# A change to a kernel

A Trainium2 kernel in raw Bass. Each change is traced through the code before it is run; then its result is given, and at the end why.

## The inputs

From the reference program:

~~~python
D_MODEL = 1024
BATCH = 1
SEQ = 256
DEPTH = 2
HEAD_DIM = 64
D_MIX = D_MODEL
POOL_WIDTH = D_MIX // 4
POOL_WINDOWS = (2, 4, 8, 16)
POOL_GROUP = POOL_WIDTH // len(POOL_WINDOWS)
MOBA_WIDTH = D_MIX // 4
MOBA_HEADS = MOBA_WIDTH // HEAD_DIM
MOBA_BLOCK = 256
MOBA_TOPK = 3
MOBA_QCHUNK = 32
DIL_WIDTH = D_MIX // 4
DIL_HEADS = DIL_WIDTH // HEAD_DIM
DILATIONS = ((128, 1), (512, 4), (2048, 16))
CONV_WIDTH = D_MIX - POOL_WIDTH - MOBA_WIDTH - DIL_WIDTH
CONV_KERNEL = 31
ROPE_THETA = 500000.0
ROPE_DIMS = HEAD_DIM // 4
D_FF = 2816
RMS_EPS = 1e-6
LN_EPS = 1e-5
NEG_INF = -1e30
OFF_POOL = 0
OFF_MOBA = OFF_POOL + POOL_WIDTH
OFF_DIL = OFF_MOBA + 3 * MOBA_WIDTH
OFF_CONV = OFF_DIL + 3 * DIL_WIDTH
D_IN = OFF_CONV + 2 * CONV_WIDTH
GRID_W = 64
CTX_LEN = 256
EPS = 1e-6
NEG_INF_2 = -1e30
MIX_WIDTH = D_MODEL
A_GROUPS = 4
A_CHUNK = 128
A_WIDTH = MIX_WIDTH // 2
A_GDIM = A_WIDTH // A_GROUPS
B_HEADS = 8
B_WIDTH = MIX_WIDTH - A_WIDTH
B_HDIM = B_WIDTH // B_HEADS
def setup_inputs(seed=0):
    out = dict(first_inputs(seed))
    for name, value in second_inputs(seed + 1).items():
        if name != "x":
            out[name + "_2"] = value
    return out
def setup_inputs(seed=0):
    import zlib
    import numpy as np
    out = dict(_drawn_inputs(seed))
    spreads = {}
    factors = {'conv_b': 6.396,
     'conv_ln_b': 8.0,
     'a_b_s_2': 3.235,
     'a_v_g_2': 5.624,
     'b_rpb_2': 6.343,
     'c_q_g_2': 8.0,
     'c_k_g_2': 8.0,
     'conv_b_2': 5.417}
    for name, (base, spread) in spreads.items():
        noise = np.random.default_rng([zlib.crc32(name.encode()), seed]).standard_normal(out[name].shape)
        drawn = base * np.exp(spread * noise) if base else spread * noise
        out[name] = __import__('jax').numpy.asarray(drawn.astype(out[name].dtype))
    for name, factor in factors.items():
        out[name] = (out[name] * factor).astype(out[name].dtype)
    return out
~~~

## The kernel

This version passes the check below. Parts that the changes do not touch are left out, as marked.

~~~python
from contextlib import ExitStack
import numpy as np
import concourse.bass as bass
from concourse import mybir
F = mybir.dt.float32
R = mybir.dt.float32r
I32 = mybir.dt.int32
ACT = mybir.ActivationFunctionType
ALU = mybir.AluOpType
AX = mybir.AxisListType.X
MUL, ADD, SUB = ALU.mult, ALU.add, ALU.subtract
DEPTH = 2
# ... lines 13 to 22 left out
    at, out = 0, {}
# ... lines 24 to 28 left out
    def __init__(self, sem, step):
        self.sem, self.step, self.count, self.at, self.known = sem, step, 0, {}, False
    def tick(self, key):
        self.count += self.step
        self.also(key)
        return self.sem, self.step
    def also(self, key):
        if not self.known:
            self.at[key] = self.count
# ... lines 38 to 70 left out
def program(nc, a, out):
    with ExitStack() as ctx:
        def sb(name, shape, dt=F):
            return ctx.enter_context(nc.sbuf_tensor("s_" + name, shape, dt))
# ... lines 75 to 77 left out
        X = sb("X", [128, 2, 8, 256])
        xh = sb("xh", [128, 8, 512], R)
        xl = sb("xl", [128, 8, 512], R)
        big = sb("big", [128, 11264])
        hh = sb("hh", [128, 2, 512], R)
        hl = sb("hl", [128, 2, 512], R)
        tmp = sb("tmp", [128, 6, 512])
        aux = sb("aux", [128, 2, 512])
# ... lines 86 to 93 left out
        st = sb("st", [128, 8, 16])
# ... lines 95 to 99 left out
        ps = [ctx.enter_context(nc.psum_tensor(f"ps{i}", [128, 512], F)) for i in range(8)]
        signals = []
        def signal(name, step=1):
            signals.append(Signal(ctx.enter_context(nc.semaphore("s_" + name)), step))
            return signals[-1]
        x_in, vec_in, ca_in, pos_in = (signal(n, 16) for n in ("x_in", "vec_in", "ca_in", "pos_in"))
# ... lines 106 to 112 stand in the diff
        half, shifted, y_out, table = (signal(n) for n in ("half", "shifted", "y_out", "table"))
        w_low, x_low, summed, scaled = (signal(n) for n in ("w_low", "x_low", "summed", "scaled"))
        normed, hidden, resid, tapped = (signal(n) for n in ("normed", "hidden", "resid", "tapped"))
        roped, masked, row_max, divided = (signal(n) for n in ("roped", "masked", "row_max", "divided"))
        modulated, angle, centred, mixed = (signal(n) for n in ("modulated", "angle", "centred", "mixed"))
        biased, cleared = (signal(n) for n in ("biased", "cleared"))
        def const(name):
            i, n = ca_at[name]
            return ca[:, i:i + n]
# ... lines 122 to 132 left out
        def pair(ap):
            return ap.rearrange("p (a t) -> p a t", t=256)
        def both(t):
            return t.unsqueeze(1).to_broadcast([128, 2, 256])
        def T(i):
            return tmp[:, i, :]
# ... lines 139 to 142 left out
        order = weight_order()
        unit = {nj: u for u, nj in enumerate(order)}
# ... lines 145 to 174 left out
        before = {("mix", 0): ("ffn1", 0), ("ffn2", 0): ("mix", 0), ("ffn1", 1): ("ffn2", 0), ("mix", 1): ("ffn1", 1),
                  ("ffn2", 1): ("mix", 1), ("final", 0, 0): ("ffn2", 1)}
# ... lines 177 to 182 left out
        qk = {n: big[:, 1084 + 512 * i:1596 + 512 * i] for i, n in enumerate(("qd", "kd", "qm", "km"))}
        vs = {n: big[:, 3132 + 512 * i:3644 + 512 * i].rearrange("p (a f) -> p a f", f=256)
              for i, n in enumerate(("vd", "vm"))}
        U = big[:, 9728:10272].rearrange("p (c t) -> p c t", t=272)
        W1 = big[:, 10272:10816].rearrange("p (c t) -> p c t", t=272)
        W2 = aux[:, :, :].rearrange("p a t -> p (a t)")[:, 0:544].rearrange("p (c t) -> p c t", t=272)
        cos1, sin1 = ropes[:, 0, :], ropes[:, 1, :]
        Qe = big[:, 0:2048].rearrange("p (c t) -> p c t", t=512)
        Ke = big[:, 2048:4096].rearrange("p (c t) -> p c t", t=512)
# ... lines 192 to 197 stand in the diff
        k_places = [big[:, 10240:10752], big[:, 10752:11264], cb[:, 768:1280], cb[:, 1280:1792]]
        fill_bank = {}
        mixer_bank = {x: 6 - n % 2 for n, x in enumerate(
            [("in", 7), ("in", 8), ("in", 0), ("in", 4), ("in", 5), ("rope", "qd"), ("in", 6), ("rope", "kd"), ("fill", 0),
             ("fill", 1), ("in", 1), ("in", 2), ("rope", "qm"), ("in", 3), ("rope", "km"), ("fill", 2), "pool",
             ("fill", 3), ("fill", 4), ("fill", 5), ("fill", 6), "mean", ("fill", 7), "stat", "rs", ("fill", 8)] + [("out", j) for j in range(4)])}
# ... lines 204 to 214 left out
        class Heads:
            def __init__(self, name, heads, E, PT, out_at, sbank, tbank, obank):
                self.name, self.heads, self.E, self.PT, self.out_at = name, heads, E, PT, out_at
                self.sbank, self.tbank, self.obank = sbank, tbank, obank
            def pair_of(self, p):
                return [(2 * p + i, self.heads[2 * p + i]) for i in range(2)]
            def e(self, h, q, W):
                return self.E[h % len(self.E)](q, 0, W)
            def pt(self, h):
                return self.PT[h % 2].rearrange("p (c t) -> p c t", t=256)
            def banks2(self, h):
                return self.heads[h]["W"][1] == 512
            def bank(self, h, q):
                return self.sbank[2 * q + h % 2] if self.banks2(h) else self.sbank[h % 2]
            def score(self, h, q):
                W, off = self.heads[h]["W"][q], 0 if self.banks2(h) else 256 * q
                return ps[self.bank(h, q)][:, off:off + W]
        def mixer_heads(l):
            heads = []
            for kind in "dm":
                for h in range(4):
                    rb, c = 64 * (h % 2), h // 2
                    mk = pair(one("dilated" if kind == "d" else "causal"))
                    heads.append({
# ... lines 239 to 243 left out
                        "k": lambda W, K=qk["k" + kind], rb=rb, c=c: K[rb:rb + 64, 256 * c:256 * c + W],
                        "v": lambda kc, kind=kind, h=h: vs["v" + kind][:, kc, 64 * h:64 * h + 64],
                        "qk_in": [roped[("mix", l), "q" + kind], roped[("mix", l), "k" + kind]],
                        "v_in": [copied[("mix", l), "v" + kind]]})
            return Heads(
                ("mix", l), heads,
# ... lines 250 to 279 stand in the diff
            heads = []
# ... lines 281 to 296 stand in the diff
            def load(*which):
                for name, j in which:
                    u = unit[name, j]
                    if u >= SLOTS:
                        sp.wait_ge(*w_low[u - SLOTS])
                    sp.dma_start(raw[:, u % SLOTS, :], a[name][j]).then_inc(*raw_in[u % SLOTS].tick(u))
            sp.dma_start(X[:, 1, :, :], a["x"]).then_inc(*x_in.tick(0))
            load(*order[0:1])
            sp.dma_start(ca[:, :], a["c_all"]).then_inc(*ca_in.tick(0))
            load(*order[1:3])
            sp.dma_start(ropes[:, 0, :].bitcast(I32), a["pos"]).then_inc(*pos_in.tick(0))
            load(*order[3:4])
            for f in range(2):
                sp.dma_start(ada_buf(f), a["w_ada"][f]).then_inc(*ada_in[f].tick(f))
            load(*order[4:10])
            sp.dma_start(cb[:, 0:c1_n], a["c_one"]).then_inc(*cb_in.tick("one"))
            second = unit["ffn2_gate", 12] + 3
            load(*order[10:second])
            sp.wait_ge(*product[("mix", 1), "out", 3])
            sp.dma_start(cb[:, 0:c2_n], a["c_two"]).then_inc(*cb_in.tick("two"))
# ... lines 317 to 331 stand in the diff
        def tensor(pe):
            freed = {}
            def claim(b):
                if b in freed:
                    pe.wait_ge(*freed[b])
            def mm(o, lhsT, rhs, start, stop):
                return pe.matmul(o, lhsT, rhs, start=start, stop=stop, skip_group_check=True)
# ... lines 339 to 346 left out
            def chunks(u, banks, keys, N, x_waits=None, k_major=False, lo=0, aside={}, at=None, last=True):
# ... lines 348 to 354 left out
                for n, (k, c) in enumerate(steps):
# ... lines 356 to 361 left out
                    off = (256 * c if one_bank else 0) if at is None else at[0]
# ... lines 363 to 368 left out
            def tokens(u, banks, keys, tiles, x_waits=None, together=False, aside={}, last=True, source=None):
# ... lines 370 to 375 left out
                for n, (k, i) in enumerate(steps):
# ... lines 377 to 385 left out
                    W, L = w_cols(u, k, 0, 256)
# ... lines 387 to 417 left out
            def stat(key, t, b, ready):
                pe.wait_ge(*ready)
                claim(b)
                for t_ in range(2):
                    for h in range(2):
                        at = 256 * h + 128 * t_
                        m = mm(ps[b][:, 2 * t_:2 * t_ + 2], T(t)[:, at:at + 128], const("mean1024")[:, 0:2],
                               t_ + h == 0, True)
                m.then_inc(*product.tick((key, "stat")))
                freed[b] = rooted[key]
# ... lines 428 to 543 left out
            def scores(H, p):
                for q in range(2):
                    for h, hd in H.pair_of(p):
                        if H.banks2(h) or q == 0:
                            claim(H.bank(h, q))
                        for w in hd["qk_in"]:
                            pe.wait_ge(*w)
                        mm(H.score(h, q), hd["q"](q), hd["k"](hd["W"][q]), True, True).then_inc(
                            *product.tick((H.name, "s", h, q)))
                        freed[H.bank(h, q)] = (masked if hd["mask"] else exped)[H.name, h, q if H.banks2(h) else 1]
            def turns(H, p):
                for h, hd in H.pair_of(p):
                    for q in range(2):
                        b = H.tbank[q]
                        claim(b)
                        pe.wait_ge(*divided[H.name, h, q])
                        e = H.e(h, q, hd["W"][q])
                        for kc in range(hd["W"][q] // 128):
                            m = pe.transpose(ps[b][:, 128 * kc:128 * kc + 128], e[:, 128 * kc:128 * kc + 128],
                                             const("ident"))
                        m.then_inc(*product.tick((H.name, "t", h, q)))
                        freed[b] = turned[H.name, h, q]
            def values(H, p):
                b = H.obank[p % len(H.obank)]
                claim(b)
                (h0, hd0), (h1, hd1) = H.pair_of(p)
                pe.wait_ge(*turned[H.name, h1, 1])
                for w in hd1["v_in"]:
                    pe.wait_ge(*w)
                nkc = hd0["W"][1] // 128
                for kc in range(nkc):
                    for h, hd in H.pair_of(p):
                        lo = 128 if hd["W"][0] <= 128 * kc else 0
                        r = 64 * (h % 2)
# ... lines 578 to 583 stand in the diff
                g = [0]
                def bank():
                    g[0] += 1
                    return 5 + g[0] % 2
                def project(j, after, x_waits=None, aside={}):
                    b = bank()
                    chunks(unit["w_in", 9 * l + j], [b], [(s, "in", j)], 256, x_waits, x_waits is not None, aside=aside)
                    freed[b] = after
                def rope(n, t):
# ... lines 593 to 595 left out
                    mm(ps[b][:, :], const("rope1"), T(t), True, True).then_inc(*product.tick((s, "rope", n)))
                    freed[b] = roped[s, n, "sin"]
                def value(j, n):
                    b = bank()
                    tokens(unit["w_in", 9 * l + j], [b], [(s, "in", j)], (0, 1))
                    freed[b] = copied[s, n]
# ... lines 602 to 680 left out
            def even():
# ... lines 682 to 714 left out
                project(4, [0, 1], [copied["even", "qk", 4, c] for c in range(2)])
                project(5, [2, 3], [copied["even", "qk", 5, c] for c in range(2)])
                gate(0, 4)
                gate(1, 5)
                project(6, [6, 7], [copied["even", "qk", 6, c] for c in range(2)])
# ... lines 720 to 735 stand in the diff
                out_proj(0, "w_out_ab", (0, 1), waits, {
                    (1, 1): {6: lambda: bound_stat(B[0], 0, 0), 11: lambda: bound_spread(B[0], 0, 2)},
                    (2, 1): {13: lambda: bound_stat(B[0], 1, 1)},
                    (3, 1): {2: lambda: bound_spread(B[0], 1, 3)}})
            def conv_ffn(l, streams, first_banks, first_aside, rotation, down_aside):
# ... lines 741 to 743 left out
                def banks():
                    r[0] += len(streams)
                    return [rotation[n % 8] for n in range(r[0] - len(streams), r[0])]
                for n, q in enumerate(streams):
                    for i in range(2):
                        u = unit["w_up", 22 * l + 11 * i]
                        keys = [(s, "up", i, 0, c) for c in range(len(streams))]
# ... lines 751 to 766 left out
            def odd():
# ... lines 768 to 819 left out
                def step3():
# ... lines 821 to 824 left out
                def step4():
                    turn("q2", 4, 2, 0, 512)
                    scale("q3", 0, 0)
                def step5():
                    turn("q3", 0, 3, 0, 512)
                chunks(u[2], [4], [("odd", "q", 2)], 256, aside={3: step0, 11: step1})
# ... lines 831 to 845 stand in the diff
                ffn("ffn1", l, ("mix", l))
                mixer(l)
# ... lines 848 to 870 left out
        def scalar(act):
# ... lines 872 to 877 left out
            def high_after(u):
                for n in given_to.get(u, ()):
                    high(n)
# ... lines 881 to 969 left out
            def exps(H, p):
                for h, hd in H.pair_of(p):
                    for q in range(2):
                        act.wait_ge(*row_max[H.name, h, q if H.banks2(h) else 1])
                        W, e = hd["W"][q], H.e(h, q, hd["W"][q])
                        if not hd["mask"] and h >= len(H.E):
                            act.wait_ge(*product[H.name, "t", h - len(H.E), 1])
                        c = cols(2 * h + q)
                        act.activation(e, e if hd["mask"] else H.score(h, q), ACT.Exp, bias=c[:, 0:1], scale=hd["scale"],
                                       accum_out=c[:, 2:3]).then_inc(*exped.tick((H.name, h, q)))
            def turned_out(H, p):
                for h, hd in H.pair_of(p):
                    for q in range(2):
                        act.wait_ge(*product[H.name, "t", h, q])
                        if p and q == 0:
                            act.wait_ge(*product[H.name, "o", p - 1])
                        W = hd["W"][q]
                        act.activation(H.pt(h)[:, 0:W // 128, 128 * q:128 * q + 128],
                                       ps[H.tbank[q]][:, 0:W].rearrange("p (c t) -> p c t", t=128),
                                       ACT.Copy).then_inc(*turned.tick((H.name, h, q)))
            def out_high(H, p):
# ... lines 991 to 996 stand in the diff
                g = [0]
                def bank():
                    g[0] += 1
                    return 5 + g[0] % 2
                def step(j, n, t):
                    b = bank()
                    act.wait_ge(*product[s, "in", j])
                    act.activation(T(t), ps[b][:, :], ACT.Copy).then_inc(*copied.tick((s, n)))
                    high_after(unit["w_in", 9 * l + j])
                def value(j, n):
                    b = bank()
                    act.wait_ge(*product[s, "in", j])
                    for t in range(2):
                        act.activation(vs[n][:, t, :], ps[b][:, 256 * t:256 * t + 256], ACT.Copy,
                                       scale=Rc[:, t:t + 1]).then_inc(*copied.tick((s, n)))
                    high_after(unit["w_in", 9 * l + j])
# ... lines 1013 to 1142 left out
            def even():
# ... lines 1144 to 1160 left out
                for j in (2, 3):
                    for n in range(2):
                        act.wait_ge(*product["even", "va", j, n])
                        act.activation(VA[:, 2 * n:2 * n + 2, 256 * (j - 2):256 * (j - 2) + 256],
                                       pair(ps[{0: 4, 1: 0}[n] + j - 2][:, :]), ACT.Gelu_apprx_tanh).then_inc(
                                           *gated.tick(("even", "va", j, n)))
                for j, banks in ((0, (2, 3)), (1, (6, 7))):
                    for c in range(2):
                        act.wait_ge(*product["even", "u", j, c])
                        act.activation(Ue[:, 2 * j + c, :], ps[banks[c]][:, :], ACT.Gelu_apprx_tanh).then_inc(
                            *gated.tick(("even", "u", j, c)))
                high_after(u[1])
                for t in range(4):
                    act.wait_ge(*centred["even", "var", t])
                    act.activation(cols(t)[:, 0:1], cols(t)[:, 7:8], ACT.Sqrt, bias=v("eps6")).then_inc(
                        *rooted.tick(("even", t)))
# ... lines 1177 to 1203 stand in the diff
                bound_bank(B[1], 0, 1, 2)
                high_after(uo[0])
                for j in range(1, 4):
# ... lines 1207 to 1221 left out
            def conv_ffn(l, streams, first_banks, rotation, chain):
# ... lines 1223 to 1227 left out
                def middle(i, j, bs):
                    for c, b in enumerate(bs):
# ... lines 1230 to 1234 left out
                        for k, sl in subs:
                            f = 22 * i + 2 * j + k
                            act.activation(pair(T(t))[:, sl, :], pair(ps[b][:, :])[:, sl, :], ACT.Identity,
                                           bias=v("conv_b_2", 44 * l + f), scale=v("conv_w_2", 132 * l + 44 + f)).then_inc(
# ... lines 1239 to 1270 left out
            def odd():
# ... lines 1272 to 1287 left out
                def root(x, n, at):
                    act.wait_ge(*product["odd", "root", {"k0": "k1", "q0": "q1"}.get(x, x)])
                    act.activation(hcol[:, 16 * n:16 * n + 8], ps[{"q3": 1}.get(x, 6)][:, at:at + 8], ACT.Sqrt,
                                   bias=v("eps6")).then_inc(*rooted.tick(("odd", x)))
# ... lines 1292 to 1306 left out
                for n in range(2):
                    act.wait_ge(*normed["odd", f"k{n}"])
                    act.activation(Ko[:, n, 256:512], T(n)[:, 256:512], ACT.Copy).then_inc(*copied.tick(("odd", "k ctx", n)))
# ... lines 1310 to 1312 left out
                for kv in range(4):
                    act.wait_ge(*roped["odd", "k"])
                    act.wait_ge(*copied["odd", "k ctx", 1])
                    act.activation(k_places[kv][0:64, :], Ko[64 * (kv % 2):64 * (kv % 2) + 64, kv // 2, :],
                                   ACT.Copy).then_inc(*copied.tick(("odd", "k", kv)))
                square("q3", 0, 5, ("odd", "q", 3))
                high_after(u[3])
# ... lines 1320 to 1337 stand in the diff
                    high_after(unit["w_out_c", j])
                bound_root(B, 0, 4)
# ... lines 1340 to 1380 left out
        def vector(dve):
# ... lines 1382 to 1385 left out
            def low_after(u):
                for n in given_to.get(u, ()):
                    low_part(n)
# ... lines 1389 to 1398 left out
                    dve.tensor_scalar(t[:, 128 * t_:128 * t_ + 128], const("ident"), R_[:, 2 + t_:3 + t_], 256.0, MUL,
                                      MUL).then_inc(*scaled.tick((key, "diag")))
# ... lines 1401 to 1419 left out
                    dve.tensor_scalar(T(4)[:, 128 * t:128 * t + 128], const("ident"), Rc[:, t:t + 1], 256.0, MUL,
                                      MUL).then_inc(*scaled.tick((s, "diag")))
# ... lines 1422 to 1507 left out
            def masks(H, p):
                for h, hd in H.pair_of(p):
# ... lines 1510 to 1524 left out
                    for q in range(2):
                        c = cols(2 * h + q)
                        if hd["mask"]:
                            dve.wait_ge(*masked[H.name, h, q])
                            src = H.e(h, q, hd["W"][q])
                        else:
                            dve.wait_ge(*product[H.name, "s", h, q if H.banks2(h) else 1])
                            src = H.score(h, q)
# ... lines 1533 to 1540 left out
            def divide(H, p):
                for h, hd in H.pair_of(p):
                    for q in range(2):
                        c = cols(2 * h + q)
                        dve.wait_ge(*exped[H.name, h, q])
                        dve.reciprocal(c[:, 3:4], c[:, 2:3]).then_inc(*divided.tick((H.name, h, q, "r")))
                    for q in range(2):
                        e, c = H.e(h, q, hd["W"][q]), cols(2 * h + q)
                        dve.wait_ge(*divided[H.name, h, q, "r"])
                        dve.tensor_scalar(e, e, c[:, 3:4], None, MUL).then_inc(*divided.tick((H.name, h, q)))
            def out_low(H, p):
# ... lines 1552 to 1557 stand in the diff
                at = mixer_bank
                dve.wait_ge(*copied[s, "roots"])
                dve.wait_ge(*product[s, "in", 7])
                dve.tensor_tensor(hc[:, :, 30:286], pair(ps[at["in", 7]][:, :]), both(Rb), MUL).then_inc(
                    *mixed.tick((s, "a")))
                low_after(unit["w_in", 9 * l + 7])
                dve.wait_ge(*product[s, "in", 8])
                dve.tensor_tensor(pair(T(4)), pair(ps[at["in", 8]][:, :]), both(Rb), MUL).then_inc(*mixed.tick((s, "g")))
                dve.wait_ge(*copied["sin", 0])
                dve.tensor_tensor(cosR, cos1, Rb, MUL).then_inc(*mixed.tick((s, "cos")))
                dve.tensor_tensor(sinR, sin1, Rb, MUL).then_inc(*mixed.tick((s, "sin")))
# ... lines 1569 to 1579 left out
                def conv(n):
                    for k, c in taps[:n]:
                        wk = v("conv_w", 62 * l + 2 * k + c)
                        src = hc[:, c, k:k + 256]
# ... lines 1584 to 1609 left out
                        window((g, "sum"), dve.tensor_tensor(dst[:, :, lo:272], src[:, :, lo:272],
                                                             src[:, :, lo - sh:272 - sh], ADD))
# ... lines 1612 to 1745 left out
            def even():
# ... lines 1747 to 1770 left out
                for t in range(4):
                    src, c = VA[:, t, :], cols(t)
# ... lines 1773 to 1780 left out
                    dve.tensor_scalar(src, src, c[:, 6:7], c[:, 1:2], SUB, MUL).then_inc(*centred.tick(("even", "y", t)))
                    dve.wait_ge(*centred["even", "y", t])
                    dve.tensor_tensor(src, src, two("a_v_g"), MUL).then_inc(*centred.tick(("even", t)))
                bs = two("a_b_s").rearrange("p (g i) -> p g i", g=4)
                low_after(u[1])
                for g, b in ((0, 4), (1, 5), (2, 0), (3, 3)):
# ... lines 1787 to 1790 left out
                    dve.tensor_tensor(t.rearrange("p (n i) -> p n i", i=128),
                                      ps[b][:, :].rearrange("p (n i) -> p n i", i=128),
                                      bs[:, g, :].unsqueeze(1).to_broadcast([128, 4, 128]), ADD).then_inc(
                                          *mixed.tick(("even", "gate", g)))
# ... lines 1795 to 1814 stand in the diff
                for b in range(1, 4):
                    bound_sum(B[0], b)
# ... lines 1817 to 1883 left out
            def odd():
# ... lines 1885 to 1894 left out
                low_after(u[4])
                cos2, sin2 = two("cos2"), two("sin2")
                def root(x, t, n):
                    c = hcol[:, 16 * n:16 * n + 16]
# ... lines 1899 to 1907 stand in the diff
                def turn_q(j, t, b):
                    x = ("odd", f"q{j}")
                    dve.wait_ge(*normed[x])
                    dve.wait_ge(*roped[("odd", "q", j - 2) if j >= 2 else ("odd", "k")])
                    rope_pair(x, ("odd", "turn", f"q{j}"), T(t), b, big[:, 512 * j:512 * j + 512], cos2, sin2,
# ... lines 1913 to 1916 left out
                    dve.tensor_tensor(T(5)[:, at], ps[2][:, at], sin2, MUL).then_inc(*roped.tick(("odd", x, "sin")))
                    dve.tensor_tensor(Ko[:, n, 0:256], T(n)[:, 0:256], cos2, MUL).then_inc(*roped.tick(("odd", x, "cos")))
# ... lines 1919 to 1933 left out
                for kv in range(4):
                    dve.wait_ge(*roped["odd", "k"])
                    dve.wait_ge(*copied["odd", "k ctx", 1])
                    dve.tensor_copy(k_places[kv][64:128, :], Ko[64 * (kv % 2):64 * (kv % 2) + 64, kv // 2, :]).then_inc(
# ... lines 1938 to 1940 left out
                scale("q2", 4, 0, ("odd", "q", 2))
                root("q3", 0, 2)
                low_after(u[3])
# ... lines 1944 to 1957 stand in the diff
                    bound_sum(B, b)
                    low_after(unit["w_out_c", b])
# ... lines 1960 to 1995 left out
        def gpsimd(pool):
            pool.memset(cpad[:, :, :], 0.0).then_inc(*cleared.tick("cpad"))
            for l in range(DEPTH):
                pool.wait_ge(*cleared["u", 0] if l else cleared["cpad"])
                pool.wait_ge(*x_low[("ffn1", l), "h", 10])
# ... lines 2001 to 2003 left out
                    pool.wait_ge(*product[("mix", 0), "pool"])
                pool.memset(U[:, :, 0:16], 0.0).then_inc(*cleared.tick(("u", l)))
# ... lines 2006 to 2015 stand in the diff
        for x in signals:
            x.known, x.count = True, 0
# ... lines 2018 to 2063 left out
    qc, kc = np.arange(64)[:, None], np.arange(64)[None, :]
# ... lines 2065 to 2091 left out
    const = np.broadcast_to(np.array([[1e-6, 1e-5]], np.float32), (128, 2))
# ... lines 2093 to 2133 left out
~~~

## The check

Each version is built for the chip and then run in the instruction-level simulator with its race detector on. The run must end, and the outputs must be finite and agree with the reference within bounds. A version can fail by a data race, a semaphore race, a deadlock, NaN or inf, wrong values, a read of memory that it has not written, or a refusal by the build. The simulator fills memory that was never written with NaN and refuses most reads of bytes that still belong to an earlier tile. The race detector takes semaphore waits and drains, with what follows from them, as order. Queue order serves between TensorE's matmuls and transposes, except in the row-tile case below; on another engine it does not order a compute instruction's write after an earlier compute instruction's read, whatever the distance. It also counts as data races, when nothing orders them, two engines on one PSUM bank and 32-partition quadrant, reads included; two matmuls from different row tiles of one tiling mode into one bank and quadrant; and two Pool instructions in which different Q7 cores both read or both write the same 16 partitions, the cores being counted from each operand's start partition. A wait on an engine's compute instruction covers its earlier compute instructions. Most reads of SBUF or PSUM bytes last written under another tensor's name are refused, padding included.

## Change 1, to the kernel above

~~~diff
--- before.py
+++ after.py
@@ -106,7 +106,7 @@
         cb_in, ctx_in, out_done = (signal(n, 16) for n in ("cb_in", "ctx_in", "out_done"))
         raw_in = [signal(f"raw_in{i}", 16) for i in range(SLOTS)]
         ada_in = [signal(f"ada_in{i}", 16) for i in range(2)]
-        bias_in = [signal(f"bias_in{i}", 16) for i in range(2)]
+        bias_in = [signal(f"bias_in{i}", 16) for i in range(4)]
         product = signal("product")
         w_high, x_high, squared, rooted = (signal(n) for n in ("w_high", "x_high", "squared", "rooted"))
         gated, copied, exped, turned = (signal(n) for n in ("gated", "copied", "exped", "turned"))
@@ -192,6 +192,7 @@
         Ve = big[:, 4096:6144].rearrange("p (a f) -> p a f", f=512)
         Ue = big[:, 6144:8192].rearrange("p (c t) -> p c t", t=512)
         VA = big[:, 8192:10240].rearrange("p (a f) -> p a f", f=512)
+        bias_at = [aux[:, 0, :], aux[:, 1, :], big[:, 10240:10752], big[:, 10752:11264]]
         Qo = big[:, 0:2048].rearrange("p (c t) -> p c t", t=256)
         Ko = big[:, 2048:3072].rearrange("p (c t) -> p c t", t=512)
         Vo = big[:, 3072:4096].rearrange("p (a f) -> p a f", f=256)
@@ -250,30 +251,48 @@
                 [lambda q, lo, hi, i=i: X[:, 1, 2 * i + q, lo:hi] for i in range(4)],
                 [big[:, 4156 + 512 * i:4668 + 512 * i] for i in range(2)],
                 lambda p: mix_at(4 + p if p < 2 else p), (0, 1), (2, 3), (4,))
+        class Attention:
+            def __init__(self, name, heads, E, PT, out_at, sbank, tbank, obank):
+                self.name, self.heads, self.E, self.PT, self.out_at = name, heads, E, PT, out_at
+                self.sbank, self.tbank, self.obank = sbank, tbank, obank
+                self.units = []
+                for p in range(len(heads) // 2):
+                    self.units += [(p, 0), (p, 1)] if heads[2 * p]["keys"] == 512 else [(p, None)]
+            def pair_of(self, u):
+                p = self.units[u][0]
+                return [(i, self.heads[2 * p + i]) for i in range(2)]
+            def ends(self, u):
+                return self.units[u][1] != 0
+            def last_of(self, p):
+                return max(u for u, (n, _) in enumerate(self.units) if n == p)
+            def parts(self, u):
+                q = self.units[u][1]
+                return [(0, 0, 256), (1, 256, 256)] if q is None else [(q, 0, 512)]
+            def bank(self, u, i):
+                return self.sbank[2 * (u % 2) + i]
+            def e(self, u, i):
+                return self.E[2 * (u % 2) + i]
+            def stat(self, u, what, i=0, j=0, n=1):
+                k = {"max": 0, "sum": 4, "over": 8}[what] + len(self.parts(u)) * i + j
+                return st[:, u % 8, k:k + n]
+            def pt(self, u, i):
+                t = self.PT[i].rearrange("p (c t) -> p c t", t=256)
+                q = self.units[u][1]
+                return t[:, 2 * (u % 2):2 * (u % 2) + 2, :] if q is None else t[:, 0:4, 128 * q:128 * q + 128]
         def even_heads():
             heads = []
-            for h in range(8):
-                rb, c = 64 * (h % 2), h // 2
+            for h in range(16):
+                rb, c, ctx_ = 64 * (h % 2), h % 8 // 2, h // 8
                 heads.append({
-                    "W": (512, 512), "scale": 1.0,
-                    "mask": lambda q, h=h: [(0, 256, pair(aux[:, h % 2, :])[:, q, :]), (256, 512, None)],
-                    "mask_in": [biased[h]],
-                    "q": lambda q, rb=rb, c=c: Qe[rb:rb + 64, c, 128 * q:128 * q + 128],
-                    "k": lambda W, rb=rb, c=c: Ke[rb:rb + 64, c, 0:W],
-                    "v": lambda kc, h=h: Ve[:, kc, 64 * h:64 * h + 64],
-                    "qk_in": [copied["even", "qk", 7, 1]], "v_in": [copied["even", "v", h // 4, 1]]})
-            for h in range(8):
-                rb, c = 64 * (h % 2), h // 2
-                heads.append({
-                    "W": (256, 256), "scale": 0.125, "mask": None,
-                    "q": lambda q, rb=rb, c=c: Qe[rb:rb + 64, c, 256 + 128 * q:384 + 128 * q],
-                    "k": lambda W, rb=rb, c=c: Ke[rb:rb + 64, c, 256:256 + W],
-                    "v": lambda kc, h=h: Ve[:, 2 + kc, 64 * h:64 * h + 64],
-                    "qk_in": [copied["even", "qk", 7, 1]], "v_in": [copied["even", "v", h // 4, 1]]})
-            return Heads(
-                "even", heads,
-                [lambda q, lo, hi, i=i: big[:, 8192 + 1024 * i + 512 * q + lo:8192 + 1024 * i + 512 * q + hi]
-                 for i in range(3)] + [lambda q, lo, hi: tmp[:, 4 + q, lo:hi]],
+                    "keys": 256 if ctx_ else 512,
+                    "mask": None if ctx_ else lambda q, h=h: pair(bias_at[h % 4])[:, q, :],
+                    "mask_in": [] if ctx_ else [biased[h]],
+                    "q": lambda q, rb=rb, c=c, o=256 * ctx_: Qe[rb:rb + 64, c, o + 128 * q:o + 128 * q + 128],
+                    "k": Ke[rb:rb + 64, c, 256 * ctx_:512],
+                    "v": lambda kc, h=h, o=2 * ctx_: Ve[:, o + kc, 64 * (h % 8):64 * (h % 8) + 64],
+                    "qk_in": [copied["even", "qk", 7, 1]], "v_in": [copied["even", "v", h % 8 // 4, 1]]})
+            return Attention(
+                "even", heads, [big[:, 8192 + 512 * i:8704 + 512 * i] for i in range(4)],
                 [tmp[:, 2 * i:2 * i + 2, :].rearrange("p a t -> p (a t)") for i in range(2)],
                 lambda p: out_both(4 + p % 4, 256 * (p // 4)), (0, 1, 2, 3), (4, 5), (6, 7))
         def odd_heads():
@@ -281,16 +300,14 @@
             for h in range(16):
                 kv, rb, c = h // 4, 64 * (h % 2), h // 2
                 heads.append({
-                    "W": (512, 512), "scale": 0.125, "mask": None,
+                    "keys": 512, "mask": None,
                     "q": lambda q, rb=rb, c=c: Qo[rb:rb + 64, c, 128 * q:128 * q + 128],
-                    "k": lambda W, rb=rb, kv=kv: k_places[kv][rb:rb + 64, 0:W],
+                    "k": k_places[kv][rb:rb + 64, :],
                     "v": lambda kc, kv=kv: Vo[:, kc, 64 * kv:64 * kv + 64],
                     "qk_in": [roped["odd", "q", c // 2], copied["odd", "k", 3], mixed["odd", "k", 3]],
                     "v_in": [copied["odd", "v", 1]]})
-            return Heads(
-                "odd", heads,
-                [lambda q, lo, hi, i=i: big[:, 4096 + 1024 * i + 512 * q + lo:4096 + 1024 * i + 512 * q + hi]
-                 for i in range(4)],
+            return Attention(
+                "odd", heads, [big[:, 4096 + 512 * i:4608 + 512 * i] for i in range(4)],
                 [big[:, 8192 + 1024 * i:9216 + 1024 * i] for i in range(2)],
                 lambda p: out_both(p, 0), (0, 1, 2, 3), (4, 5), (6, 7))
         def sync(sp):
@@ -317,15 +334,15 @@
             sp.dma_start(X[:, 1, :, :], a["ctx"]).then_inc(*ctx_in.tick(0))
             wo = unit["w_out_ab", 0]
             load(*order[second:wo + 1])
-            for h in range(2):
-                sp.dma_start(aux[:, h, :], a["bias"][h]).then_inc(*bias_in[h].tick(h))
+            for h in range(4):
+                sp.dma_start(bias_at[h], a["bias"][h]).then_inc(*bias_in[h].tick(h))
             load(*order[wo + 1:wo + 3])
-            for p in range(1, 4):
-                load(order[wo + 2 + p])
-                for h in (2 * p, 2 * p + 1):
-                    sp.wait_ge(*masked["even", h - 2, 1])
-                    sp.dma_start(aux[:, h % 2, :], a["bias"][h]).then_inc(*bias_in[h % 2].tick(h))
-            load(*order[wo + 6:])
+            for h in range(4, 8):
+                if h % 2 == 0:
+                    load(order[wo + 1 + h // 2])
+                sp.wait_ge(*masked["even", h // 2 * 2 - 3, h % 2])
+                sp.dma_start(bias_at[h % 4], a["bias"][h]).then_inc(*bias_in[h % 4].tick(h))
+            load(*order[wo + 5:])
             sp.wait_ge(*resid["f", 1, 0, 3])
             sp.dma_start(out, X[:, 0, :, :]).then_inc(*out_done.tick(0))
             sp.wait_ge(*out_done[0])
@@ -578,6 +595,50 @@
                         m = mm(ps[b][r:r + 64, lo:256], hd["v"](kc), H.pt(h)[:, kc, lo:256], kc == 0, kc == nkc - 1)
                 m.then_inc(*product.tick((H.name, "o", p)))
                 freed[b] = x_low[H.name, "o", p]
+            def unit_scores(A, u):
+                for j, (q, off, n) in enumerate(A.parts(u)):
+                    for i, hd in A.pair_of(u):
+                        if j == 0:
+                            claim(A.bank(u, i))
+                            for w in hd["qk_in"]:
+                                pe.wait_ge(*w)
+                        mm(ps[A.bank(u, i)][:, off:off + n], hd["q"](q), hd["k"], True, True).then_inc(
+                            *product.tick((A.name, "s", u, i)))
+                        freed[A.bank(u, i)] = exped[A.name, u, i]
+            def unit_turns(A, u):
+                for i, hd in A.pair_of(u):
+                    b = A.tbank[i]
+                    claim(b)
+                    pe.wait_ge(*divided[A.name, u, i])
+                    for c in range(4):
+                        m = pe.transpose(ps[b][:, 128 * c:128 * c + 128], A.e(u, i)[:, 128 * c:128 * c + 128],
+                                         const("ident"))
+                    m.then_inc(*product.tick((A.name, "t", u, i)))
+                    freed[b] = turned[A.name, u, i]
+            def unit_values(A, u):
+                p, q = A.units[u]
+                b = A.obank[p % 2]
+                if q != 1:
+                    claim(b)
+                pe.wait_ge(*turned[A.name, u, 1])
+                at = slice(0, 256) if q is None else slice(128 * q, 128 * q + 128)
+                n = 2 if q is None else 4
+                for kc in range(n):
+                    for i, hd in A.pair_of(u):
+                        for w in hd["v_in"]:
+                            pe.wait_ge(*w)
+                        m = mm(ps[b][64 * i:64 * i + 64, at], hd["v"](kc), A.pt(u, i)[:, kc, :], kc == 0, kc == n - 1)
+                m.then_inc(*product.tick((A.name, "pv", u)))
+                if A.ends(u):
+                    product.also((A.name, "o", p))
+                    freed[b] = x_low[A.name, "o", p]
+            def attend(A, n):
+                if n < len(A.units):
+                    unit_scores(A, n)
+                if n >= 3:
+                    unit_values(A, n - 3)
+                if 2 <= n < len(A.units) + 2:
+                    unit_turns(A, n - 2)
             def mixer(l):
                 s = ("mix", l)
                 H = mixer_heads(l)
@@ -720,16 +781,14 @@
                 gate(2, 0)
                 project(7, [1, 2], [copied["even", "qk", 7, c] for c in range(2)])
                 gate(3, 3)
-                for i in range(10):
-                    if i < 8:
-                        scores(H, i)
-                    if i < 2:
-                        tokens(u[8 + i], [6, 7], [("even", "v", i, 0), ("even", "v", i, 1)], (0, 1, 2, 3))
-                        freed[6], freed[7] = copied["even", "v", i, 0], copied["even", "v", i, 1]
-                    if i >= 2:
-                        values(H, i - 2)
-                    if 1 <= i < 9:
-                        turns(H, i - 1)
+                def value(i):
+                    tokens(u[8 + i], [6, 7], [("even", "v", i, 0), ("even", "v", i, 1)], (0, 1, 2, 3))
+                    freed[6], freed[7] = copied["even", "v", i, 0], copied["even", "v", i, 1]
+                value(0)
+                for n in range(len(H.units) + 3):
+                    if n == 2:
+                        value(1)
+                    attend(H, n)
                 B = [("m", 0, q) for q in range(2)]
                 waits = [[[mixed["even", "x", k]] if k < 4 else [x_low["even", "o", 4 * q + k - 4]] for k in range(8)]
                          for q in range(2)]
@@ -831,15 +890,11 @@
                 freed[4] = copied["odd", "q", 2]
                 chunks(u[3], [5], [("odd", "q", 3)], 256, aside={3: step2})
                 freed[5] = copied["odd", "q", 3]
-                tokens(u[5], [6, 7], [("odd", "v", 0), ("odd", "v", 1)], (0, 1, 2, 3), aside={1: step3, 9: step4, 17: step5})
+                tokens(u[5], [6, 7], [("odd", "v", 0), ("odd", "v", 1)], (0, 1, 2, 3),
+                       aside={1: step3, 9: step4, 17: step5, 23: lambda: attend(H, 0), 25: lambda: attend(H, 1)})
                 freed[6], freed[7] = copied["odd", "v", 0], copied["odd", "v", 1]
-                for i in range(10):
-                    if i < 8:
-                        scores(H, i)
-                    if i >= 2:
-                        values(H, i - 2)
-                    if 1 <= i < 9:
-                        turns(H, i - 1)
+                for n in range(2, len(H.units) + 3):
+                    attend(H, n)
                 out_proj(1, "w_out_c", (0,), [[[x_low["odd", "o", k]] for k in range(8)]], {})
             C = ("pre", 0, 1)
             for l in range(DEPTH):
@@ -991,6 +1046,36 @@
                 act.wait_ge(*product[H.name, "o", p])
                 act.activation(H.out_at(p)[0], ps[H.obank[p % len(H.obank)]][:, 0:256],
                                ACT.Copy).then_inc(*x_high.tick((H.name, "o", p)))
+            def unit_exps(A, u):
+                for i, hd in A.pair_of(u):
+                    act.wait_ge(*row_max[A.name, u, i])
+                    if u >= 2:
+                        act.wait_ge(*product[A.name, "t", u - 2, i])
+                    for j, (q, off, n) in enumerate(A.parts(u)):
+                        act.activation(A.e(u, i)[:, off:off + n], ps[A.bank(u, i)][:, off:off + n], ACT.Exp,
+                                       bias=A.stat(u, "max", i, j), accum_out=A.stat(u, "sum", i, j)).then_inc(
+                                           *exped.tick((A.name, u, i)))
+            def unit_turned(A, u):
+                for i, hd in A.pair_of(u):
+                    act.wait_ge(*product[A.name, "t", u, i])
+                    if u >= 2:
+                        act.wait_ge(*product[A.name, "pv", u - 2])
+                    src = ps[A.tbank[i]][:, :]
+                    if A.units[u][1] is None:
+                        src, dst = (src.rearrange("p (q c t) -> p q c t", q=2, t=128),
+                                    A.pt(u, i).rearrange("p c (q t) -> p q c t", t=128))
+                    else:
+                        src, dst = src.rearrange("p (c t) -> p c t", t=128), A.pt(u, i)
+                    act.activation(dst, src, ACT.Copy).then_inc(*turned.tick((A.name, u, i)))
+            def attend(A, n, between=None):
+                if 1 <= n <= len(A.units):
+                    unit_exps(A, n - 1)
+                if between:
+                    between()
+                if n >= 3 and A.ends(n - 3):
+                    out_high(A, A.units[n - 3][0])
+                if 2 <= n < len(A.units) + 2:
+                    unit_turned(A, n - 2)
             def mixer(l):
                 s = ("mix", l)
                 H = mixer_heads(l)
@@ -1177,27 +1262,22 @@
                 for j, banks in ((4, (0, 1)), (5, (2, 3)), (6, (6, 7)), (7, (1, 2))):
                     for c in range(2):
                         act.wait_ge(*product["even", "u", j, c])
-                        act.activation((Qe if j < 6 else Ke)[:, 2 * (j % 2) + c, :], ps[banks[c]][:, :],
-                                       ACT.Copy).then_inc(*copied.tick(("even", "qk", j, c)))
+                        act.activation((Qe if j < 6 else Ke)[:, 2 * (j % 2) + c, :], ps[banks[c]][:, :], ACT.Copy,
+                                       scale=1.0 if j < 6 else 0.125).then_inc(*copied.tick(("even", "qk", j, c)))
                     high_after(u[j])
-                for i in range(10):
-                    if i < 8:
-                        exps(H, i)
-                    if i < 2:
-                        for n in range(2):
-                            act.wait_ge(*product["even", "v", i, n])
-                            act.activation(Ve[:, 2 * n:2 * n + 2, 256 * i:256 * i + 256], pair(ps[6 + n][:, :]),
-                                           ACT.Copy).then_inc(*copied.tick(("even", "v", i, n)))
-                        high_after(u[8 + i])
-                    if 1 <= i < 5:
-                        g = i - 1
-                        act.wait_ge(*mixed["even", "u", g])
-                        act.wait_ge(*product["unit", u[9]])
-                        act.activation(xh[:, g, :], Ue[:, g, :], ACT.Copy).then_inc(*x_high.tick(("even", "x", g)))
-                    if i >= 2:
-                        out_high(H, i - 2)
-                    if 1 <= i < 9:
-                        turned_out(H, i - 1)
+                def value(i):
+                    for n in range(2):
+                        act.wait_ge(*product["even", "v", i, n])
+                        act.activation(Ve[:, 2 * n:2 * n + 2, 256 * i:256 * i + 256], pair(ps[6 + n][:, :]),
+                                       ACT.Copy).then_inc(*copied.tick(("even", "v", i, n)))
+                    high_after(u[8 + i])
+                def gated_high(g):
+                    act.wait_ge(*mixed["even", "u", g])
+                    act.wait_ge(*product["unit", u[9]])
+                    act.activation(xh[:, g, :], Ue[:, g, :], ACT.Copy).then_inc(*x_high.tick(("even", "x", g)))
+                value(0)
+                for n in range(len(H.units) + 3):
+                    attend(H, n, (lambda: value(1)) if n == 2 else (lambda: gated_high(n - 3)) if 3 <= n < 7 else None)
                 B = [("m", 0, q) for q in range(2)]
                 uo = [unit["w_out_ab", j] for j in range(4)]
                 bound_bank(B[0], 0, 0, 2)
@@ -1320,18 +1400,15 @@
                 copy("q2", 4, 4, "q_g", ("odd", "q", 2))
                 root("q3", 2, 0)
                 copy("q3", 0, 5, "q_g", ("odd", "q", 3))
+                attend(H, 0)
+                attend(H, 1)
                 for n in range(2):
                     act.wait_ge(*product["odd", "v", n])
                     act.activation(Vo[:, 2 * n:2 * n + 2, :], pair(ps[6 + n][:, :]), ACT.Copy).then_inc(
                         *copied.tick(("odd", "v", n)))
                 high_after(u[5])
-                for i in range(10):
-                    if i < 8:
-                        exps(H, i)
-                    if i >= 2:
-                        out_high(H, i - 2)
-                    if 1 <= i < 9:
-                        turned_out(H, i - 1)
+                for n in range(2, len(H.units) + 3):
+                    attend(H, n)
                 B = ("m", 1, 0)
                 for j in range(4):
                     bound_bank(B, j, j, 2)
@@ -1552,6 +1629,39 @@
                 high, low = H.out_at(p)
                 dve.wait_ge(*x_high[H.name, "o", p])
                 dve.tensor_tensor(low, ps[H.obank[p % len(H.obank)]][:, 0:256], f32(high), SUB).then_inc(*x_low.tick((H.name, "o", p)))
+            def unit_maxima(A, u):
+                for i, hd in A.pair_of(u):
+                    S, parts = ps[A.bank(u, i)], A.parts(u)
+                    dve.wait_ge(*product[A.name, "s", u, i])
+                    if hd["mask"]:
+                        for w in hd["mask_in"]:
+                            dve.wait_ge(*w)
+                        dve.tensor_tensor(S[:, 0:256], S[:, 0:256], hd["mask"](parts[0][0]), ADD).then_inc(
+                            *masked.tick((A.name, u, i)))
+                        dve.wait_ge(*masked[A.name, u, i])
+                    if u >= 8:
+                        dve.wait_ge(*divided[A.name, u - 8, 1])
+                    n = len(parts)
+                    dve.tensor_reduce(A.stat(u, "max", i, 0, n), S[:, :].rearrange("p (j w) -> p j w", j=n) if n > 1 else
+                                      S[:, :], AX, ALU.max, negate=True).then_inc(*row_max.tick((A.name, u, i)))
+            def unit_divide(A, u):
+                n = len(A.parts(u))
+                dve.wait_ge(*exped[A.name, u, 1])
+                dve.reciprocal(A.stat(u, "over", n=2 * n), A.stat(u, "sum", n=2 * n)).then_inc(
+                    *divided.tick((A.name, u, "r")))
+                dve.wait_ge(*divided[A.name, u, "r"])
+                for i, hd in A.pair_of(u):
+                    for j, (q, off, w) in enumerate(A.parts(u)):
+                        e = A.e(u, i)[:, off:off + w]
+                        dve.tensor_scalar(e, e, A.stat(u, "over", i, j), None, MUL).then_inc(
+                            *divided.tick((A.name, u, i)))
+            def attend(A, n):
+                if 2 <= n < len(A.units) + 2:
+                    unit_divide(A, n - 2)
+                if n < len(A.units):
+                    unit_maxima(A, n)
+                if n >= 3 and A.ends(n - 3):
+                    out_low(A, A.units[n - 3][0])
             def mixer(l):
                 s = ("mix", l)
                 H = mixer_heads(l)
@@ -1795,20 +1905,16 @@
                     dve.wait_ge(*mixed["even", "gate", g])
                     dve.wait_ge(*gated["even", "u", g // 2, g % 2])
                     dve.tensor_tensor(Ue[:, g, :], t, Ue[:, g, :], MUL).then_inc(*mixed.tick(("even", "u", g)))
-                for i in range(10):
-                    if 1 <= i < 9:
-                        divide(H, i - 1)
-                    if i < 8:
-                        masks(H, i)
-                    if i < 2:
-                        low_after(u[8 + i])
-                    if 1 <= i < 5:
-                        g = i - 1
+                low_after(u[8])
+                for n in range(len(H.units) + 3):
+                    attend(H, n)
+                    if n == 2:
+                        low_after(u[9])
+                    if 4 <= n < 8:
+                        g = n - 4
                         dve.wait_ge(*x_high["even", "x", g])
                         dve.tensor_tensor(xl[:, g, :], Ue[:, g, :], f32(xh[:, g, :]), SUB).then_inc(
                             *mixed.tick(("even", "x", g)))
-                    if i >= 2:
-                        out_low(H, i - 2)
                 B = [("m", 0, q) for q in range(2)]
                 uo = [unit["w_out_ab", j] for j in range(4)]
                 low_after(uo[0])
@@ -1899,9 +2005,9 @@
                     dve.wait_ge(*rooted["odd", x])
                     dve.reciprocal(c[:, 8:16], c[:, 0:8]).then_inc(*scaled.tick(("odd", x, "r")))
                     dve.wait_ge(*scaled["odd", x, "r"])
-                    dve.tensor_copy(T(t).rearrange("p (n f) -> p n f", f=64),
-                                    c[:, 8:16].unsqueeze(2).to_broadcast([128, 8, 64])).then_inc(
-                                        *scaled.tick(("odd", x)))
+                    dve.tensor_scalar(T(t).rearrange("p (n f) -> p n f", f=64),
+                                      c[:, 8:16].unsqueeze(2).to_broadcast([128, 8, 64]), 0.125 if x[0] == "k" else 1.0,
+                                      None, MUL).then_inc(*scaled.tick(("odd", x)))
                 def scale(x, t, b, key):
                     dve.wait_ge(*copied[key])
                     dve.tensor_tensor(T(t), T(t), ps[b][:, :], MUL).then_inc(*normed.tick(("odd", x)))
@@ -1944,14 +2050,11 @@
                 turn_q(2, 4, 2)
                 scale("q3", 0, 0, ("odd", "q", 3))
                 turn_q(3, 0, 3)
+                attend(H, 0)
+                attend(H, 1)
                 low_after(u[5])
-                for i in range(10):
-                    if 1 <= i < 9:
-                        divide(H, i - 1)
-                    if i < 8:
-                        masks(H, i)
-                    if i >= 2:
-                        out_low(H, i - 2)
+                for n in range(2, len(H.units) + 3):
+                    attend(H, n)
                 B = ("m", 1, 0)
                 low_after(unit["w_out_c", 0])
                 for b in range(1, 4):
@@ -2006,10 +2109,10 @@
             pool.wait_ge(*cleared["u", 1])
             pool.wait_ge(*cb_in["two"])
             for h in range(8):
-                pool.wait_ge(*bias_in[h % 2][h])
+                pool.wait_ge(*bias_in[h % 4][h])
                 if h:
                     pool.wait_ge(*biased[h - 1])
-                t = pair(aux[:, h % 2, :])
+                t = pair(bias_at[h % 4])
                 pool.tensor_tensor(t, t, both(two("near")), ADD).then_inc(*biased.tick(h))
         for f in (sync, tensor, scalar, vector, gpsimd):
             f(Counting())
~~~

### Trace

1. Hunks in order.
- `bias_in` grows to 4 semaphores.
- `bias_at` adds `big[:, 10240:10752]` and `big[:, 10752:11264]` to the two `aux` rows.
- `Attention` replaces `Heads` for even and odd: `st`, E, PT, banks 0-3, 4-5, 6-7.
- Head lists change: no `scale`, `k` becomes a plain access pattern, E shrinks to four 512-column slots.
- Sync: bias loads and weight loads are re-timed.
- TensorE: `unit_scores`, `unit_turns`, `unit_values`, `attend`; even `value(0)` and `value(1)` move; odd scores move into `aside` 23 and 25.
- ScalarE: `unit_exps`, `unit_turned`, `attend`; K copies take 0.125.
- VectorE: `unit_maxima`, `unit_divide`, `attend`; odd `root` folds 0.125 into k.
- Pool: `bias_in[h % 4]`, `bias_at[h % 4]`.

2. Units. Even has 16 heads: pairs 0-3 have 512 keys and give u=0..7 as (p,0),(p,1); pairs 4-7 give u=8..11 with `None`. Odd gives u=0..15. The even loop runs n=0..14: scores 0..11, exps at n=1..12, turns at n=2..13, values at n=3..14. All units are covered; `ends(n-3)` stays in range.

3. Bias reuse. For h=4 sync waits `masked["even", 1, 0]`; h=5 waits (1,1); h=6 waits (3,0); h=7 waits (3,1). Units 0 and 1 read biases 0 and 1, units 2 and 3 read biases 2 and 3, so each wait names the last reader of its slot. That mask waited `biased`, which waited the previous DMA, so the second increment of `bias_in[0]` (16 to 32) follows the wait for 16. Loads: before, units wo+3, wo+4, wo+5 and then wo+6 on; now wo+3, wo+4, then wo+5 on. None is lost.

4. Is `big[10240:11264]` free when biases 2 and 3 arrive? `VA` ends at 10240. The printed users of the tail are `W1`, used by the mixer, and `k_places`, used in odd; the old even E also reached 11264. Sync has passed `product[("mix", 1), "out", 3]` and the weight waits up to `w_low[wo - SLOTS]`, which the old `aux` DMA also followed. `SLOTS`, the FFN buffers and early even lines are left out. No printed line reads the tail in that interval, and odd's writes come after the masks.

5. E against `VA`, both from 8192. `unit_exps` for u=0 waits `row_max`, VectorE waited `product` of score 0, and TensorE issued `gate(3,3)` before it. Matmuls complete in program order per the Trainium skill's TensorE page, so the gates' reads are finished. Slot reuse: exps of u waits `product[A.name, "t", u - 2, i]`, the last reader.

6. `st` columns. One part: max 0-1, sum 4-5, over 8-9. Two parts: max 0-3, sum 4-7, over 8-11. These fit in 16. Unit 8 reuses slot 0 and waits `divided[A.name, u - 8, 1]`, which follows the last scalar read of unit 0's `over` and the exps that read its max. The sum is written after `row_max` of the same unit. Earlier even uses `cols(t)[:, 1:2]` as a scalar, closed by the wait on `centred["even", "y", t]`. The reciprocal to `tensor_scalar` hazard on VectorE has its own wait, `divided[A.name, u, "r"]`, as the VectorE page demands.

7. PSUM scores. Bank is `2*(u%2)+i`, so one bank takes only row tile i from the attention heads, and other users are closed by `claim`. For u=8 two matmuls write columns 0:256 and 256:512, both with start. The second clears only bits, as the PSUM page states, and the first's data stays. VectorE waits `"s", u, i`, whose last tick is the second part. The mask writes fp32 back to PSUM, legal for VectorE with one PSUM and one SBUF input; `masked` is waited before the reduce. ScalarE waits `row_max`, and TensorE returns only after `exped`. No two engines share a bank.

8. PT at the change of unit kind. Unit 7 reads columns 128:256 of all four chunks; unit 8 writes chunks 0-1 at all columns. `unit_turned(8)` waits `pv` of unit 6 only. Is unit 7's read open? In TensorE's n=10, `unit_values(A, 7)` is issued before `unit_turns(A, 8)`, and ScalarE waits `"t", 8, i`. That wait covers pv 7. The layout holds: transpose blocks c=0,1 are q=0 and c=2,3 are q=1; source `q c t` and destination `p q c t` have equal shape [128,2,2,128].

9. Output bank. Unit (p,0) claims, (p,1) does not and writes columns 128:256. Its start clears bits of the two quadrants but not unit 0's data. `product.also((A.name, "o", p))` records the last count. Out copies run only for `ends`. The claim of p+2 waits `x_low` of p.

10. Deadlock at n. TensorE's scores n needs exps n-2 (ScalarE n-1), which needs row_max n-2 (VectorE n-2) and turns n-4 (TensorE n-2): all earlier. Before that ScalarE ran turned n-4 and out_high n-5, fed by TensorE n-2. Values n-3 needs turned n-3 (ScalarE n-1), fed by turns n-3 at TensorE n-1. Turns n-2 needs divide n-2, which needs exps n-2 and, in VectorE's queue, maxima n-1 and out_low n-4; both are fed. The obank claim for single units needs at the latest out_low n-5 at VectorE n-2. No cycle.

11. Even `value`. Unit u[8] now runs before scores 0, and both `high_after(u[8])` and `low_after(u[8])` move ahead accordingly. Unit u[9] runs at TensorE n=2; ScalarE copies it at n=2 between exps 1 and turned 0; VectorE's `low_after(u[9])` follows attend 2. `gated_high(0)` at n=3 waits `product["unit", u[9]]` before overwriting `xh`; VectorE reads it at n=4. Could `low_after` meet a raw load held by the mask waits? The load of wo+3 precedes the first such wait, and the next needs only masks of unit 1, done before n=2 ends.

12. Odd hoist. `aside` 23 and 25 come after `step5` at 17 and among 8 k × 4 tiles = 32 steps if one step is one (k, i); the step list is left out. Banks 0-3 are disjoint from 6 and 7. Turn q3 is issued at 17; VectorE's `turn_q(3, 0, 3)` precedes attend 0; ScalarE's `root("q3", ...)` and the k copies precede its attend. The `freed` entries for 0-3 were already set by the steps in `turn`, `scale` and `root`, whose bodies are left out; the old scores took the same entries. E begins at 4096, just past `Vo`, so exps 0 before the Vo copy does not overlap it.

13. Values. Even K carries 0.125, matching the old 0.125 in the context heads; the masked heads' old factor lay in lines left out. Odd k0 and k1 carry 0.125 through `root`; context columns pass through the same T(n), and rope is linear. The exp bias is the negated maximum of already scaled scores, so the softmax is unchanged.

14. Weighing. The riskiest new access is ScalarE's write of PT for unit 8 over unit 7's columns, closed by the wait on `product[A.name, "t", u, i]` behind values 7 in TensorE order. The bias placement in the tail of `big` keeps some doubt because its early users are left out. No printed line shows a fault; the forecast is a pass.

Verdict before the run: it passes the check (chance of passing: 80 in 100).

### Result

The version passed the check. It also gave the right result on a Trainium2 chip.

## Why change 1 passed

A near version deadlocked:

~~~text
DeadlockException: Deadlock detected!
simulate(): machine quiescent with 27 timeline(s) still parked — deadlock:
  core 0 I-12725: parked on SemWait { wait: SyncWait { sync_type: semaphore, id: 140, ant_name: Some("s_divided"), wait_mode: sem_ge_imm, wait_value: Some(110), wait_reg: None }, receive_overhead_ns: 29 }
  core 0 I-17500: parked on SemWait { wait: SyncWait { sync_type: semaphore, id: 116, ant_name: Some("s_product"), wait_mode: sem_ge_imm, wait_value: Some(625), wait_reg: None }, receive_overhead_ns: 8 }
[cut]
~~~

From that version to this one:

~~~diff
--- before.py
+++ after.py
@@ -629,5 +629,5 @@
                             pe.wait_ge(*w)
                         m = mm(ps[b][64 * i:64 * i + 64, at], hd["v"](kc), A.pt(u, i)[:, kc, :], kc == 0, kc == n - 1)
-                m.then_inc(*product.tick((A.name, "v", u)))
+                m.then_inc(*product.tick((A.name, "pv", u)))
                 if A.ends(u):
                     product.also((A.name, "o", p))
@@ -1060,5 +1060,5 @@
                     act.wait_ge(*product[A.name, "t", u, i])
                     if u >= 2:
-                        act.wait_ge(*product[A.name, "v", u - 2])
+                        act.wait_ge(*product[A.name, "pv", u - 2])
                     src = ps[A.tbank[i]][:, :]
                     if A.units[u][1] is None:
~~~

The easiest break was a name. In odd, `tokens(u[5], ...)` ticks the V projection under `("odd", "v", 0)` and `("odd", "v", 1)`, and ScalarE's `Vo` copy waits `product["odd", "v", n]`. `also` stores `self.at[key] = self.count`, and all engines are first run with `Counting()`, so a later tick under the same key replaces the value.

The near version ticked `(A.name, "v", u)` in `unit_values`. For units 0 and 1 of odd that is the projection's key, so the `Vo` copy waited for attention output 0. That output needs `copied["odd", "v", 1]`, which the copy itself ticks, and `turned`, issued after it on ScalarE. This is a cycle. Even escapes: its projection keys have four parts.

The message fits. The printed `divided` ticks give 64 for two mixers and 44 for even, so odd unit 0 has 109 for the reciprocals and 110 for its first divide: likely TensorE in `unit_turns`. VectorE likely stops in `low_after(u[5])`, in `low_part`, whose body is left out. The wait on `s_product` 625 is likely the copy. The message names neither instruction.

The key `"pv"` keeps the names apart. The rule comes from the code. The reported chip result was also right.

The trace in hindsight. Step 4 has one slip: it names only `W1` and `k_places` as printed users of the tail of `big`, but `U` is `big[:, 9728:10272]` and also reaches into 10240:10272. `U` is a mixer buffer like `W1`, and the check passed, so the slip did no harm. No other false step was found. The forecast rests on steps 3 and 5 to 10, which close the bias slots, E, `st`, banks, PT and queue order. Step 8's `pv` waits are sound, but nothing asks whether the new keys are unique. Step 10 counts trips yet leaves out the `v_in` waits and the `Vo` copy placed between ScalarE's `attend(H, 1)` and `attend(H, 2)`, where the near version stopped. Steps 4, 11 and 12 rested partly on left-out lines: early users of the tail of `big`, the weight helpers, the step list and `turn`. The pass settles those doubts for this version.

To carry over. When a change adds ticks to a signal whose wait values are looked up by key after a counting pass, compare each new key, with its real indices, against every key already ticked on that signal.
